# A change to a kernel

A Trainium2 kernel in Tile for eight cores. Each change is traced through the code before it is run; then its result is given, and at the end why.

## The inputs

From the reference program:

~~~python
D_MODEL = 1024
BATCH = 1
SEQ = 1024
DEPTH = 1
GLA_HEADS = 4
GLA_DK = D_MODEL // 2
GLA_DV = D_MODEL
GLA_HK = GLA_DK // GLA_HEADS
GLA_HV = GLA_DV // GLA_HEADS
GLA_RANK = 16
GLA_TAU = 16.0
GLA_CHUNK = 64
SB_HEADS = 8
SB_WIDTH = D_MODEL
SB_HD = SB_WIDTH // SB_HEADS
SB_BLOCK = 128
N_BRANCH = 2
EPS = 1e-6
SPLIT_SIZES = [GLA_DK, GLA_DK, GLA_DV, GLA_DV, GLA_RANK,
               SB_WIDTH, SB_WIDTH, SB_WIDTH, SB_WIDTH, N_BRANCH * D_MODEL]
SPLIT_IDX = [int(v) for v in np.cumsum(SPLIT_SIZES)[:-1]]
IN_COLS = int(sum(SPLIT_SIZES))
kernel_name = "gla_stickbreaking_gated_hybrid"
_drawn_inputs = setup_float32
def setup_float32(seed: int = 0) -> dict:
    key = jax.random.key(0)
    ks = jax.random.split(key, 12)
    f = jnp.float32
    x = jax.random.normal(ks[0], (BATCH, SEQ, D_MODEL), f)
    norm_g = 1.0 + 0.02 * jax.random.normal(ks[1], (D_MODEL,), f)
    w_in = jax.random.normal(ks[2], (D_MODEL, IN_COLS), f) * D_MODEL ** -0.5
    w_dec_up = jax.random.normal(ks[3], (GLA_RANK, GLA_DK), f) * GLA_RANK ** -0.5
    b_dec = 0.1 * jax.random.normal(ks[4], (GLA_DK,), f)
    gla_norm_g = 1.0 + 0.02 * jax.random.normal(ks[5], (GLA_HV,), f)
    w_pa = jax.random.normal(ks[6], (GLA_DV, D_MODEL), f) * GLA_DV ** -0.5
    w_pb = jax.random.normal(ks[7], (SB_WIDTH, D_MODEL), f) * SB_WIDTH ** -0.5
    b_gate = 0.01 * jax.random.normal(ks[8], (N_BRANCH * D_MODEL,), f)
    w_o = jax.random.normal(ks[9], (D_MODEL, D_MODEL), f) * D_MODEL ** -0.5
    final_g = 1.0 + 0.02 * jax.random.normal(ks[10], (D_MODEL,), f)
    return {"x": x, "norm_g": norm_g, "w_in": w_in, "w_dec_up": w_dec_up, "b_dec": b_dec,
            "gla_norm_g": gla_norm_g, "w_pa": w_pa, "w_pb": w_pb, "b_gate": b_gate,
            "w_o": w_o, "final_g": final_g}
def setup_float32(seed=0):
    import zlib
    import numpy as np
    out = dict(_drawn_inputs(seed))
    spreads = {}
    factors = {'norm_g': 3.724, 'b_dec': 4.247, 'gla_norm_g': 23.771, 'b_gate': 27.805, 'final_g': 8.518}
    for name, (base, spread) in spreads.items():
        noise = np.random.default_rng([zlib.crc32(name.encode()), seed]).standard_normal(out[name].shape)
        drawn = base * np.exp(spread * noise) if base else spread * noise
        out[name] = __import__('jax').numpy.asarray(drawn.astype(out[name].dtype))
    for name, factor in factors.items():
        out[name] = (out[name] * factor).astype(out[name].dtype)
    return out
def setup_inputs():
    return {k: jnp.asarray(v).astype(jnp.bfloat16) for k, v in setup_float32(0).items()}
~~~

## The kernel

This version passes the check below.

~~~python
import contextlib
import math
import numpy as np
import concourse.bass as bass
import concourse.tile as tile
from concourse import mybir
from concourse.libnrt import PhysicalAddress, get_dma_mask_from_physical, logical_to_physical_core_id
AF = mybir.ActivationFunctionType
ALU = mybir.AluOpType
BF = mybir.dt.bfloat16
F32 = mybir.dt.float32
EPS = 1e-6
GROUPS = [list(range(8))]
def input_shard_spec():
    return {}
def rev(ap):
    dims = [list(d) for d in ap.ap]
    step, n = dims[-1]
    dims[-1] = [-step, n]
    return bass.AP(ap.tensor, ap.offset + step * (n - 1), dims)
def engines_for(src, dsts, n):
    used = {}
    load = [0] * 16
    order = sorted(dsts, key=lambda d: bin(get_dma_mask_from_physical(src, d)).count("1"))
    for d in order:
        legal = [e for e in range(16) if get_dma_mask_from_physical(src, d) >> e & 1]
        pick = sorted(legal, key=lambda e: (load[e], e))[:n]
        for e in pick:
            load[e] += 1
        used[d] = sum(1 << e for e in pick)
    return used
def kernel(tc, ins, outs):
    nc = tc.nc
    x, w_in = ins["x"], ins["w_in"]
    out = outs[0]
    x2d = x[0]
    OFF_GQ, OFF_GV, OFF_GG, OFF_RK = 0, 1024, 2048, 3072
    OFF_SQ, OFF_SK, OFF_SV, OFF_SG, OFF_M = 3088, 4112, 5136, 6160, 7184
    SC = 128.0 ** -0.5
    def wcols(start, n):
        return w_in[:, bass.ds(start, n)].rearrange("(k p) c -> p k c", p=128)
    with (
        tc.sbuf_pool(name="const", bufs=1) as cp,
        tc.sbuf_pool(name="work", bufs=2) as wk,
        tc.psum_pool(name="ps", bufs=1) as ps,
        contextlib.ExitStack() as es,
    ):
        xall = cp.tile([128, 8, 1024], BF, name="xall", tag="big")
        wsq = cp.tile([128, 8, 128], BF, name="wsq", tag="wsq")
        wsk = cp.tile([128, 8, 128], BF, name="wsk", tag="wsk")
        wsg = cp.tile([128, 8, 128], BF, name="wsg", tag="wsg")
        wgx = cp.tile([128, 8, 128], BF, name="wgx", tag="wgx")
        wgg = cp.tile([128, 8, 128], BF, name="wgg", tag="wgg")
        wn = cp.tile([128, 8, 256], BF, name="wn")
        wrk = cp.tile([128, 8, 16], BF, name="wrk")
        wma = cp.tile([128, 8, 1024], BF, name="wma", tag="wma")
        wmb = cp.tile([128, 8, 1024], BF, name="wmb")
        wpa = cp.tile([128, 8, 1024], BF, name="wpa")
        wpb = cp.tile([128, 8, 1024], BF, name="wpb")
        gn8 = cp.tile([8, 128], BF, name="gn8")
        gng = cp.tile([128, 1], BF, name="gng")
        bgate = cp.tile([128, 16], BF, name="bgate")
        fg = cp.tile([128, 1024], BF, name="fg")
        wdec = cp.tile([17, 128], BF, name="wdec")
        xown = cp.tile([128, 1024], BF, name="xown")
        u = cp.tile([128, 8, 1024], BF, name="u")
        nat = cp.tile([128, 8, 256], BF, name="nat")
        gx = cp.tile([128, 1024], BF, name="gx", tag="gx")
        gx2 = cp.tile([128, 2, 1024], BF, name="gx2")
        rgla = cp.tile([128, 8, 129], BF, name="rgla")
        rsb = cp.tile([128, 8, 128], BF, name="rsb")
        es.enter_context(tc.manual_schedule(engines={
            mybir.EngineType.SP, mybir.EngineType.PE, mybir.EngineType.Activation, mybir.EngineType.DVE, mybir.EngineType.Pool}))
        nc.scalar.preload_act_table_set("natural_log_exp_and_others")
        def ld(out_, in_):
            nc.sync.dma_start(out=out_, in_=in_)
        for k in range(8):
            nc.sync.dma_start_transpose(out=xall[:, k, :], in_=x2d[:, k * 128:(k + 1) * 128])
        nc.gpsimd.dma_start(out=gn8[:], in_=ins["norm_g"][:].rearrange("(k p) -> k p", p=128))
        ident = cp.tile([128, 128], BF, name="ident")
        nc.gpsimd.memset(ident[:], 0.0)
        nc.gpsimd.affine_select(out=ident[:], in_=ident[:], compare_op=ALU.not_equal, fill=1.0,
                                base=0, pattern=[[-1, 128]], channel_multiplier=1)
        pp, pa = nc.gpsimd.partition_id(), nc.scalar.partition_id()
        def wpart(eng, w, col, k0, k1):
            eng.dma_start(out=w[:, k0:k1, :], in_=w_in[k0 * 128:k1 * 128, bass.ds(col, 128)].rearrange("(k p) c -> p k c", p=128))
        def w3(eng, p, k0, k1):
            wpart(eng, wsq, p * 128 + OFF_SQ, k0, k1)
            wpart(eng, wsk, p * 128 + OFF_SK, k0, k1)
            wpart(eng, wgx, (p >> 1) * 128 + (p & 1) * 512 + OFF_GQ, k0, k1)
        w3(nc.scalar, pa, 0, 2)
        w3(nc.gpsimd, pp, 2, 4)
        w3(nc.gpsimd, pp, 4, 6)
        w3(nc.gpsimd, pp, 6, 8)
        ld(wrk[:], wcols(OFF_RK, 16))
        pid = nc.partition_id(engines=[mybir.EngineType.SP, mybir.EngineType.Pool])
        hid = nc.s_assert_within(pid >> 1, 0, 3, skip_runtime_bounds_check_because="partition id is below 8")
        par = pid & 1
        table = np.zeros((2, 128, 2), np.float32)
        table[0, :, 0], table[0, :, 1] = -1.0 / 16, math.log(SC)
        table[1, :, 0], table[1, :, 1] = 1.0 / 16, 0.0
        esl = cp.tile([128, 2], F32, name="esl")
        ld(wdec[0:16, :], ins["w_dec_up"][:, bass.ds(hid * 128, 128)])
        ld(wdec[16:17, :], ins["b_dec"][bass.ds(hid * 128, 128)].unsqueeze(0))
        ld(wn[:, :, 0:128], wcols(pid * 128 + OFF_SV, 128))
        ld(wn[:, :, 128:256], wcols(pid * 128 + OFF_GV, 128))
        ld(esl[:], nc.inline_tensor(table, name="esltab")[bass.ds(par, 1)].rearrange("a p c -> (a p) c"))
        ld(wgg[:], wcols(pid * 128 + OFF_GG, 128))
        ld(wsg[:], wcols(pid * 128 + OFF_SG, 128))
        ld(gng[:], ins["gla_norm_g"][bass.ds(par * 128, 128)].unsqueeze(1))
        ld(bgate[:], ins["b_gate"][:].rearrange("(b p) -> p b", p=128))
        def big(dst, src2d, h):
            ld(dst[:, h * 2:h * 2 + 2, :], src2d[h * 256:h * 256 + 256, :].rearrange("(k p) c -> p k c", p=128))
        wm_a, wm_b = w_in[:, OFF_M:OFF_M + 1024], w_in[:, OFF_M + 1024:OFF_M + 2048]
        big(wma, wm_a, 0)
        cmask = cp.tile([128, 128], F32, name="cmask")
        zmask = cp.tile([128, 1024], BF, name="zmask")
        ones = cp.tile([128, 128], BF, name="ones")
        neghalf = cp.tile([128, 8], F32, name="neghalf")
        epsb = cp.tile([128, 1], F32, name="epsb")
        tri = cp.tile([128, 128], BF, name="tri")
        rkT = cp.tile([17, 1024], BF, name="rkT")
        nc.gpsimd.memset(ones[:], 1.0)
        nc.gpsimd.memset(epsb[:], EPS)
        nc.gpsimd.memset(rkT[:], 1.0)
        nc.gpsimd.memset(tri[:], 1.0)
        nc.gpsimd.affine_select(out=tri[:], in_=tri[:], compare_op=ALU.is_ge, fill=0.0,
                                base=0, pattern=[[1, 128]], channel_multiplier=-1)
        nc.gpsimd.memset(tri[0:64, 64:128], 0.0)
        nc.gpsimd.memset(zmask[:], 0.0)
        nc.gpsimd.affine_select(out=zmask[:, 896:1024], in_=zmask[:, 896:1024], compare_op=ALU.is_gt, fill=1.0,
                                base=0, pattern=[[-1, 128]], channel_multiplier=1)
        nc.gpsimd.memset(cmask[:], 1.0)
        nc.gpsimd.affine_select(out=cmask[:], in_=cmask[:], compare_op=ALU.is_ge, fill=0.0,
                                base=0, pattern=[[1, 128]], channel_multiplier=-1)
        nc.gpsimd.memset(neghalf[:], -0.5)
        def tile_ps(tag, bufs=None):
            return ps.tile([128, 512], F32, tag=tag, bufs=bufs or {"mm": 2, "z": 2, "tp": 1, "o": 1, "gg": 2}[tag], name=tag)
        def mm_ps():
            return tile_ps("mm", 2)
        def gg_ps():
            return tile_ps("gg", 2)
        yall = cp.tile([128, 8, 1024], BF, name="yall", tag="big")
        cc = es.enter_context(tc.collective(replica_groups=GROUPS, shared_outs=[gx2[:], rgla[:], rsb[:], yall[:]], sems=11))
        s_gx, s_gla, s_sb, *s_y = cc.sems
        warm = wk.tile([128, 512], BF, name="warm", tag="gl")
        nc.vector.memset(warm[:], 0.0)
        pw = tile_ps("tp", 1)
        for _ in range(6):
            nc.tensor.matmul(pw[:], lhsT=warm[:, 0:128], rhs=warm[:], start=True, stop=True)
        gnf = cp.tile([128, 8], F32, name="gnf")
        prk = gg_ps()
        pgn = ps.tile([128, 8], BF, tag="gg", bufs=2, name="pgn")
        nc.tensor.transpose(pgn[:], gn8[:], ident[0:8, 0:8])
        nc.tensor.matmul(pw[:], lhsT=warm[:, 0:128], rhs=warm[:], start=True, stop=True)
        nc.vector.tensor_copy(gnf[:], pgn[:])
        pq = [mm_ps() for g in range(2)]
        pk = [tile_ps("z") for g in range(2)]
        pgx = [tile_ps(t) for t in ("tp", "o")]
        sqs, accs = [], []
        def add_sq(k):
            if k == 0:
                accs.append(sqs[0])
                return
            an = wk.tile([128, 1024], BF, name="acc", tag="A", bufs=2)
            nc.vector.tensor_tensor(out=an[:], in0=accs[-1][:], in1=sqs[k][:], op=ALU.add)
            accs.append(an)
        qT = cp.tile([128, 1024], BF, name="qT")
        kT = cp.tile([128, 1024], BF, name="kT")
        def acc_mm(w, p, k):
            for g in range(2):
                nc.tensor.matmul(p[g][:], lhsT=w[:, k, :], rhs=u[:, k, g * 512:(g + 1) * 512],
                                 start=(k == 0), stop=(k == 7))
        def rank_mm(k):
            if k == 0:
                nc.tensor.matmul(prk[:, 0:128], lhsT=warm[:, 0:128], rhs=warm[:, 0:128], start=True, stop=False)
            for i in range(8):
                nc.tensor.matmul(prk[:, i * 16:(i + 1) * 16], lhsT=u[:, k, i * 128:(i + 1) * 128], rhs=wrk[:, k, :],
                                 start=False, stop=(k == 7 and i == 7))
        for k in range(8):
            sq = wk.tile([128, 1024], BF, name="sq", tag=("sm", "PB")[k % 2])
            nc.scalar.activation(out=sq[:], in_=xall[:, k, :], func=AF.Square)
            sqs.append(sq)
            for sl in ((slice(0, 512), slice(512, 1024)) if k == 0 else (slice(0, 1024),)):
                nc.vector.tensor_scalar(out=u[:, k, sl], in0=xall[:, k, sl], scalar1=gnf[:, k:k + 1], scalar2=None, op0=ALU.mult)
            if k > 0:
                add_sq(k - 1)
            acc_mm(wsq, pq, k)
            acc_mm(wsk, pk, k)
            if k > 0:
                acc_mm(wgx, pgx, k - 1)
            if k > 5:
                for j in range(3 * k - 18, 3 * k - 15):
                    rank_mm(j)
        def nat_mm(i, p, which=3):
            for j in [i] * (which & 1) + [i + 1] * (which >> 1):
                for k in range(8):
                    nc.tensor.matmul(p[:, (j - i) * 256:(j - i) * 256 + 256], lhsT=u[:, k, j * 128:(j + 1) * 128], rhs=wn[:, k, :],
                                     start=(k == 0), stop=(k == 7))
        def nat_ev(j, p, eng):
            pj = p[:, (j & 1) * 256:(j & 1) * 256 + 256]
            if eng is nc.vector:
                nc.vector.tensor_scalar(out=nat[:, j, :], in0=pj, scalar1=rcol[:, j:j + 1], scalar2=None, op0=ALU.mult)
            else:
                nc.scalar.activation(out=nat[:, j, :], in_=pj, func=AF.Copy, scale=rcol[:, j:j + 1])
        add_sq(7)
        acc = accs[-1]
        nc.vector.tensor_copy(qT[:, 0:512], pq[0][:])
        rcol = cp.tile([128, 8], F32, name="rcol")
        rbc = cp.tile([128, 1024], F32, name="rbc")
        rbl = cp.tile([128, 1024], F32, name="rbl", tag="f4")
        def pbb(g):
            pb = gg_ps()
            nc.tensor.matmul(pb[:], lhsT=ones[:], rhs=acc[:, g * 512:(g + 1) * 512], start=True, stop=True)
            sl = slice(g * 512, (g + 1) * 512)
            nc.scalar.activation(out=rbl[:, sl], in_=pb[:], func=AF.Ln, scale=1.0 / 1024, bias=epsb[:])
        rank_mm(6)
        rank_mm(7)
        pss = prk[:, 128:136]
        for i in range(8):
            nc.tensor.matmul(pss[:, i:i + 1], lhsT=acc[:, i * 128:(i + 1) * 128], rhs=ones[:, 0:1], start=True, stop=True)
        nc.scalar.activation(out=rcol[:], in_=pss, func=AF.Ln, scale=1.0 / 1024, bias=epsb[:])
        nc.scalar.activation(out=rcol[:], in_=rcol[:], func=AF.Exp, scale=-0.5)
        rkn = cp.tile([128, 8, 16], BF, name="rkn")
        nc.vector.tensor_tensor(out=rkn[:], in0=prk[:, 0:128].rearrange("p (a b) -> p a b", a=8),
                                in1=rcol[:].unsqueeze(2).to_broadcast([128, 8, 16]), op=ALU.mult)
        pbb(0)
        acc_mm(wgx, pgx, 7)
        nc.scalar.activation(out=qT[:, 512:1024], in_=pq[1][:], func=AF.Copy)
        pn0 = mm_ps()
        nat_mm(0, pn0, 1)
        pbb(1)
        for g in range(2):
            sl = slice(g * 512, (g + 1) * 512)
            nc.scalar.activation(out=rbc[:, sl], in_=rbl[:, sl], func=AF.Exp, scale=-0.5)
        nc.scalar.preload_act_table_set("softplus")
        rq = cp.tile([128, 2, 8], F32, name="rq")
        nc.gpsimd.tensor_scalar(out=rq[:, 1, :], in0=rcol[:], scalar1=-SC, scalar2=None, op0=ALU.mult)
        spb = cp.tile([128, 8, 128], BF, name="spb", tag="sp")
        tpr = ps.tile([128, 8, 128], BF, tag="gg", bufs=2, name="tpr")
        for i in range(8):
            nc.tensor.transpose(tpr[0:16, i, :], rkn[:, i, :], ident[:])
        for g in range(2):
            nc.vector.tensor_copy(rkT[0:16, g * 512:(g + 1) * 512], tpr[0:16, g * 4:g * 4 + 4, :].rearrange("p a b -> p (a b)"))
        nat_mm(0, pn0, 2)
        for g in range(2):
            pd = gg_ps()
            for c in range(4):
                i = g * 4 + c
                nc.tensor.matmul(pd[:, c * 128:(c + 1) * 128], lhsT=rkT[:, i * 128:(i + 1) * 128], rhs=wdec[:], start=True, stop=True)
            nc.scalar.activation(out=spb[:, g * 4:g * 4 + 4, :], in_=pd[:].rearrange("p (a b) -> p a b", a=4), func=AF.Softplus, scale=-1.0)
        nc.scalar.preload_act_table_set("natural_log_exp_and_others")
        pgs = wk.tile([128, 1024], F32, name="pgs", tag="sm")
        for g in range(2):
            sl = slice(g * 512, (g + 1) * 512)
            nc.vector.tensor_tensor(out=kT[:, sl], in0=pk[g][:], in1=rbc[:, sl], op=ALU.mult)
        for g in range(2):
            sl = slice(g * 512, (g + 1) * 512)
            nc.vector.tensor_tensor(out=pgs[:, sl], in0=pgx[g][:], in1=rbc[:, sl], op=ALU.mult)
        pn2 = mm_ps()
        nat_mm(2, pn2, 1)
        E = cp.tile([128, 1024], F32, name="E", tag="f4")
        Pl = cp.tile([128, 8, 2], F32, name="Pl")
        pbc = []
        for g in range(2):
            pb = gg_ps()
            for c in range(4):
                nc.tensor.matmul(pb[:, c * 128:(c + 1) * 128], lhsT=spb[:, g * 4 + c, :], rhs=tri[:], start=True, stop=True)
            pbc.append(pb)
        nat_ev(0, pn0, nc.vector)
        nat_ev(1, pn0, nc.vector)
        for g in range(2):
            sl = slice(g * 512, (g + 1) * 512)
            nc.scalar.activation(out=E[:, sl], in_=pbc[g][:], func=AF.Exp, scale=esl[:, 0:1], bias=esl[:, 1:2])
            nc.vector.tensor_tensor(out=gx[:, sl], in0=pgs[:, sl], in1=E[:, sl], op=ALU.mult)
        for g in range(2):
            nc.scalar.activation(out=Pl[:, g * 4:g * 4 + 4, :], in_=pbc[g][:].rearrange("p (a c b) -> p a c b", c=2, b=64)[:, :, :, 63],
                                 func=AF.Exp, scale=-1.0 / 16)
        nc.scalar.preload_act_table_set("sigmoid_and_others")
        Pe, Po = Pl[:, :, 0:1], Pl[:, :, 1:2]
        hown = cp.tile([128, 8, 128], BF, name="hown")
        own = bass.ds(pid * 128, 128)
        nc.gpsimd.tensor_tensor(out=hown[:], in0=u[:, :, own], in1=rbc[:, own].unsqueeze(1).to_broadcast([128, 8, 128]), op=ALU.mult)
        gngf = cp.tile([128, 1], F32, name="gngf")
        nc.gpsimd.tensor_copy(gngf[:], gng[:])
        bgf = cp.tile([128, 16], F32, name="bgf")
        nc.gpsimd.tensor_copy(bgf[:], bgate[:])
        PeP = cp.tile([128, 8], F32, name="PeP")
        nc.gpsimd.tensor_tensor(out=PeP[:], in0=Pl[:, :, 0], in1=Pl[:, :, 1], op=ALU.mult)
        def proj(w, g, tag="mm"):
            p = tile_ps(tag)
            for k in range(8):
                nc.tensor.matmul(p[:], lhsT=w[:, k, :], rhs=u[:, k, g * 512:(g + 1) * 512],
                                 start=(k == 0), stop=(k == 7))
            return p
        def send(*sends):
            for arm in tc.SwitchCoreId([mybir.EngineType.Pool], n=128):
                rank = arm.logical % 8
                base = arm.logical - rank
                for sem, items_of, n in sends:
                    items = items_of(rank)
                    if not items:
                        continue
                    phys = [logical_to_physical_core_id(base + d, arm.node_id_4, trn_type="TRN2") for d, _, _ in items]
                    masks = engines_for(int(arm) % 128, phys, n)
                    trs = []
                    for (d, o, i), ph in zip(items, phys):
                        pa = PhysicalAddress.from_phys(ph, node_id=arm.node_id_4)
                        trs.append(bass.RemoteDMATransfer(
                            dma_engine_mask=masks[ph], src=bass.Src(i),
                            dst=bass.Dst(o, rid=pa.rid, pnc=pa.pnc, write_sem=sem.sem)))
                    cc.remote_dma_fused(trs)
        send((s_gx, lambda r: [(r & 6, gx2[:, r & 1, :], gx[:]), (r | 1, gx2[:, r & 1, :], gx[:])], 8))
        cc.wait_inc(s_gx, 16, acquire=[gx2[:]], expected_ns=2500)
        def hold(t, after):
            nc.gpsimd.tensor_copy(t, after)
        hold(wma[0:1, 2, 0:1], gx[0:1, 1023:1024])
        for h in range(1, 4):
            big(wma, wm_a, h)
        for h in range(4):
            big(wmb, wm_b, h)
        for h in range(4):
            big(wpa, ins["w_pa"], h)
        sgg = cp.tile([128, 1024], BF, name="sgg")
        ssg = cp.tile([128, 1024], BF, name="ssg")
        def gate_raw(p):
            gr = wk.tile([128, 512], BF, name="gr", tag="gr")
            nc.scalar.activation(out=gr[:], in_=p[:], func=AF.Copy)
            return gr
        def gate_gl(gr, g, eng=nc.gpsimd):
            gl = wk.tile([128, 512], BF, name="gl", tag="gl")
            eng.tensor_tensor(out=gl[:], in0=gr[:], in1=rbc[:, g * 512:(g + 1) * 512], op=ALU.mult)
            return gl
        def gate_sig(gl):
            sgt = wk.tile([128, 512], BF, name="sgt", tag="sgt")
            nc.scalar.activation(out=sgt[:], in_=gl[:], func=AF.Sigmoid)
            return sgt
        def gate_mul(dst, g, gl, sgt, eng=nc.gpsimd):
            eng.tensor_tensor(out=dst[:, g * 512:(g + 1) * 512], in0=gl[:], in1=sgt[:], op=ALU.mult)
        fillers = []
        def fill(cols):
            while fillers and cols > 0:
                c, f = fillers.pop(0)
                f()
                cols -= c
        def fill_gate(w, dst, g):
            box = []
            def one(k):
                if k == 0:
                    box.append(mm_ps())
                nc.tensor.matmul(box[0][:], lhsT=w[:, k, :], rhs=u[:, k, g * 512:(g + 1) * 512],
                                 start=(k == 0), stop=(k == 7))
            def done():
                box.append(gate_gl(gate_raw(box[0]), g) if g else gate_gl(box[0], g, nc.vector))
            def done2():
                gate_mul(dst, g, box[1], gate_sig(box[1]), nc.vector)
            fillers.extend((512, lambda k=k: one(k)) for k in range(8))
            fillers.append((0, done))
            return done2
        def fill_rows(w, rhs, q, done):
            box = []
            def one(c):
                if c == 0:
                    box.append(mm_ps())
                blk = (q * 4 + c) & 7
                for k in range(8):
                    nc.tensor.matmul(box[0][:, c * 128:(c + 1) * 128], lhsT=w[:, k, blk * 128:(blk + 1) * 128],
                                     rhs=rhs[:, k, :], start=(k == 0), stop=(k == 7))
            fillers.extend((1024, lambda c=c: one(c)) for c in range(4))
            fillers.append((0, lambda: done(box[0], q)))
        osb = cp.tile([128, 8, 128], BF, name="osb")
        sbst = {}
        PBs = [wk.tile([128, 1025], F32, name="PB", tag="PB") for _ in range(2)]
        for t in PBs:
            nc.gpsimd.memset(t[:, 1024:1025], 1.0)
        def sb_z(i):
            L = (i + 1) * 128
            il = slice(i * 128, (i + 1) * 128)
            sm = wk.tile([128, 1024], F32, name="sm", tag="sm")
            for c0 in range(0, L, 512):
                c1 = min(L, c0 + 512)
                z = tile_ps("z", 2)
                nc.tensor.matmul(z[:, 0:c1 - c0], lhsT=qT[:, il], rhs=kT[:, c0:c1], start=True, stop=True)
                nc.scalar.activation(out=sm[:, c0:c1], in_=z[:, 0:c1 - c0], func=AF.Sigmoid, scale=rq[:, 1, i:i + 1])
            sbst[i] = sm
        def sb_scan(i):
            L = (i + 1) * 128
            sm = sbst[i]
            nc.vector.tensor_tensor_scan(out=rev(PBs[i % 2][:, 1024 - L:1024]), data0=rev(sm[:, 0:L]), data1=rev(zmask[:, 1024 - L:1024]),
                                         initial=1.0, op0=ALU.mult, op1=ALU.max)
        def sb_a(i, m):
            L = (i + 1) * 128
            PB = PBs[i % 2]
            A = wk.tile([128, 1024], BF, name="A", tag="A")
            if m:
                nc.gpsimd.tensor_tensor(out=A[:, L - m:L], in0=PB[:, 1025 - m:1025], in1=PB[:, 1024 - m:1024], op=ALU.subtract)
            if L > m:
                nc.vector.tensor_tensor(out=A[:, 0:L - m], in0=PB[:, 1025 - L:1025 - m], in1=PB[:, 1024 - L:1024 - m], op=ALU.subtract)
            sbst[i] = A
        def sb_t(i):
            A = sbst[i]
            tag = {0: "gg", 2: "gg", 6: "mm"}.get(i, "tp")
            ta = ps.tile([128, 8, 128], BF, tag=tag, bufs=1 if tag == "tp" else 2, name="tp")
            for j in range(i + 1):
                nc.tensor.transpose(ta[:, j, :], A[:, j * 128:(j + 1) * 128], ident[:])
            AT = wk.tile([128, 8, 128], BF, name="AT")
            nc.scalar.activation(out=AT[:, 0:i + 1, :], in_=ta[:, 0:i + 1, :], func=AF.Copy)
            sbst[i] = AT
        ob = {}
        def sb_av(i):
            AT = sbst[i]
            if i % 4 == 3:
                ob[i // 4] = tile_ps("o", 1) if i > 3 else gg_ps()
            po = ob[i // 4]
            c = (i % 4) * 128
            for j in range(i + 1):
                nc.tensor.matmul(po[:, c:c + 128], lhsT=nat[:, j, 0:128], rhs=AT[:, j, :], start=(j == 0), stop=(j == i))
        def sb_o(h):
            nc.vector.tensor_tensor(out=osb[:, h * 4:h * 4 + 4, :], in0=ob[h][:, 0:512].rearrange("p (a t) -> p a t", a=4),
                                    in1=ssg[:, h * 512:(h + 1) * 512].rearrange("p (a t) -> p a t", a=4), op=ALU.mult)
        kt = cp.tile([128, 8, 2, 64], BF, name="kt")
        q2 = cp.tile([128, 8, 2, 64], BF, name="q2")
        kd = cp.tile([128, 8, 2, 64], BF, name="kd")
        qe, ke = gx2[:, 0, :], gx2[:, 1, :]
        ke4 = ke.rearrange("p (a c b) -> p a c b", c=2, b=64)
        qe4 = qe.rearrange("p (a c b) -> p a c b", c=2, b=64)
        ktf = kt[:].rearrange("p a c b -> p (a c b)")
        kdf = kd[:].rearrange("p a c b -> p (a c b)")
        q2f = q2[:].rearrange("p a c b -> p (a c b)")
        ogla = cp.tile([128, 8, 129], BF, name="ogla")
        at = cp.tile([128, 1024], BF, name="at", tag="wsq")
        ktn = cp.tile([128, 7, 128], BF, name="ktn", tag="wsk")
        Sb = cp.tile([128, 7, 128], BF, name="Sb", tag="wgx")
        Sf = cp.tile([128, 7, 128], F32, name="Sf", tag="sp")
        osq = cp.tile([128, 1024], BF, name="osq", tag="gx")
        hs = [slice(0, 4), slice(4, 8)]
        def gla_kt():
            for a in hs:
                nc.gpsimd.tensor_tensor(out=kt[:, a, 0, :], in0=ke4[:, a, 0, :], in1=Pe[:, a, :].to_broadcast([128, 4, 64]), op=ALU.mult)
            nc.scalar.activation(out=kt[:, :, 1, :], in_=ke4[:, :, 1, :], func=AF.Copy)
        def gla_kd():
            for a in hs:
                nc.gpsimd.tensor_tensor(out=kd[:, a], in0=kt[:, a], in1=Po[:, a, :].unsqueeze(2).to_broadcast([128, 4, 2, 64]), op=ALU.mult)
        def gla_q2():
            for a in hs:
                nc.gpsimd.tensor_tensor(out=q2[:, a, 1, :], in0=qe4[:, a, 1, :], in1=Pe[:, a, :].to_broadcast([128, 4, 64]), op=ALU.mult)
        def gla_attn():
            for h in range(2):
                pa = mm_ps()
                for c in range(4):
                    b = h * 4 + c
                    bl = slice(b * 128, (b + 1) * 128)
                    nc.tensor.matmul(pa[:, c * 128:c * 128 + 64], lhsT=ke[:, bl], rhs=qe[:, b * 128:b * 128 + 64], start=True, stop=True)
                    nc.tensor.matmul(pa[:, c * 128 + 64:c * 128 + 128], lhsT=ktf[:, bl], rhs=qe[:, b * 128 + 64:b * 128 + 128], start=True, stop=True)
                nc.vector.tensor_tensor(out=at[:, h * 512:(h + 1) * 512].rearrange("p (b t) -> p b t", b=4), in0=pa[:].rearrange("p (b t) -> p b t", b=4),
                                        in1=cmask[:].unsqueeze(1).to_broadcast([128, 4, 128]), op=ALU.mult)
        def gla_ktn():
            tk = ps.tile([128, 8, 128], BF, tag="tp", bufs=1, name="tp")
            for b in range(7):
                nc.tensor.transpose(tk[:, b, :], kdf[:, b * 128:(b + 1) * 128], ident[:])
            nc.scalar.activation(out=ktn[:], in_=tk[:, 0:7, :], func=AF.Copy)
        def gla_G():
            pG = [gg_ps(), gg_ps()]
            for b in range(7):
                nc.tensor.matmul(pG[b // 4][:, b % 4 * 128:b % 4 * 128 + 128], lhsT=ktn[:, b, :], rhs=nat[:, b, 128:256], start=True, stop=True)
            return pG
        def gla_S(pG):
            for b in range(7):
                Gb = pG[b // 4][:, b % 4 * 128:b % 4 * 128 + 128]
                if b == 0:
                    nc.vector.tensor_copy(Sf[:, 0, :], Gb)
                else:
                    nc.vector.scalar_tensor_tensor(out=Sf[:, b, :], in0=Sf[:, b - 1, :], scalar=PeP[:, b:b + 1],
                                                   in1=Gb, op0=ALU.mult, op1=ALU.add)
                if b == 3:
                    nc.gpsimd.tensor_copy(Sb[:, 0:4, :], Sf[:, 0:4, :])
            nc.gpsimd.tensor_copy(Sb[:, 4:7, :], Sf[:, 4:7, :])
        def gla_out():
            po = [gg_ps(), gg_ps()]
            for b in range(8):
                bl = slice(b * 128, (b + 1) * 128)
                pb = po[b // 4][:, b % 4 * 128:b % 4 * 128 + 128]
                nc.tensor.matmul(pb, lhsT=nat[:, b, 128:256], rhs=at[:, bl], start=True, stop=(b == 0))
                if b > 0:
                    nc.tensor.matmul(pb, lhsT=Sb[:, b - 1, :], rhs=q2f[:, bl], start=False, stop=True)
            return po
        def gla_og(po):
            og = []
            for h in range(2):
                og.append(wk.tile([128, 512], BF, name="og", tag="og"))
                nc.scalar.activation(out=og[h][:], in_=po[h][:], func=AF.Copy, scale=gngf[:])
            return og
        def gla_sq(po):
            for h in range(2):
                nc.scalar.activation(out=osq[:, h * 512:(h + 1) * 512], in_=po[h][:], func=AF.Square)
        def gla_ev(og, h, eng):
            hl = slice(h * 512, (h + 1) * 512)
            eng.tensor_tensor(out=ogla[:, h * 4:h * 4 + 4, 0:128], in0=og[h][:].rearrange("p (b t) -> p b t", b=4),
                              in1=sgg[:, hl].rearrange("p (b t) -> p b t", b=4), op=ALU.mult)
        def gla_ss():
            pso = tile_ps("z", 2)
            for b in range(8):
                nc.tensor.matmul(pso[:, b:b + 1], lhsT=osq[:, b * 128:(b + 1) * 128], rhs=ones[:, 0:1], start=True, stop=True)
            nc.vector.tensor_copy(ogla[:, :, 128], pso[:, 0:8])
        gates = cp.tile([128, 16, 128], BF, name="gates", tag="bc")
        def mg_done(p, q):
            for c in range(4):
                blk = q * 4 + c
                nc.scalar.activation(out=gates[:, blk, :], in_=p[:, c * 128:(c + 1) * 128], func=AF.Sigmoid,
                                     bias=bgf[:, blk:blk + 1])
        sb_z(7)
        nat_mm(2, pn2, 2)
        for j in (2, 3):
            nat_ev(j, pn2, nc.vector)
        p0 = proj(wgg, 0)
        p1 = proj(wgg, 1)
        sb_scan(7)
        gla_kt()
        gr0 = gate_raw(p0)
        sb_a(7, 0)
        sb_z(6)
        gr1 = gate_raw(p1)
        nc.scalar.activation(out=q2[:, :, 0, :], in_=qe4[:, :, 0, :], func=AF.Copy)
        gla_kd()
        gl0 = gate_gl(gr0, 0)
        sg0 = gate_sig(gl0)
        gl1 = gate_gl(gr1, 1)
        pn4, pn6 = gg_ps(), gg_ps()
        nat_mm(4, pn4)
        nat_mm(6, pn6, 1)
        sb_t(7)
        nat_ev(4, pn4, nc.scalar)
        nat_ev(5, pn4, nc.scalar)
        sb_scan(6)
        gla_attn()
        sb_z(5)
        nat_mm(6, pn6, 2)
        nat_ev(6, pn6, nc.scalar)
        nat_ev(7, pn6, nc.scalar)
        sb_a(6, 256)
        sb_scan(5)
        gla_ktn()
        gla_q2()
        gate_mul(sgg, 0, gl0, sg0)
        d2 = fill_gate(wsg, ssg, 1)
        d3 = fill_gate(wsg, ssg, 0)
        fill_rows(wma, hown, 0, mg_done)
        fill_rows(wma, hown, 1, mg_done)
        for q in (2, 3):
            fill_rows(wmb, hown, q, mg_done)
        fill(2048)
        sb_av(7)
        sb_t(6)
        pG = gla_G()
        sb_z(4)
        sb_a(5, 128)
        gla_S(pG)
        sb_scan(4)
        fill(1024)
        sb_t(5)
        sb_z(3)
        sg1 = gate_sig(gl1)
        gate_mul(sgg, 1, gl1, sg1)
        sb_a(4, 128)
        fill(512)
        sb_av(6)
        fill(512)
        sb_scan(3)
        fill(1024)
        po = gla_out()
        sb_z(2)
        sb_a(3, 0)
        fill(2048)
        sb_t(4)
        og = gla_og(po)
        gla_sq(po)
        gla_ev(og, 0, nc.gpsimd)
        sb_scan(2)
        sb_av(5)
        sb_a(2, 0)
        gla_ev(og, 1, nc.vector)
        sb_z(1)
        fill(1536)
        sb_t(3)
        fill(2048)
        gla_ss()
        send((s_gla, lambda r: [(d, rgla[:, r, :], ogla[:, d, :]) for d in range(8)], 2))
        cc.wait_inc(s_gla, 16, acquire=[rgla[:]], expected_ns=2500)
        hold(wpb[0:1, 0, 0:1], ogla[0:1, 7, 128:129])
        for h in range(4):
            big(wpb, ins["w_pb"], h)
        sb_av(4)
        sb_scan(1)
        sb_a(1, 0)
        d2()
        sb_o(1)
        fill(2048)
        sb_t(2)
        sb_z(0)
        fill(1024)
        sb_scan(0)
        sb_a(0, 0)
        d3()
        sb_av(3)
        fill(2560)
        sb_t(1)
        ss4 = cp.tile([128, 4], F32, name="ss4")
        nc.vector.tensor_reduce(out=ss4[:], in_=rgla[:, :, 128:129].rearrange("p (h c) o -> p h c o", c=2),
                                axis=mybir.AxisListType.XY, op=ALU.add)
        nc.vector.tensor_scalar(out=ss4[:], in0=ss4[:], scalar1=1.0 / 256, scalar2=EPS, op0=ALU.mult, op1=ALU.add)
        rn = cp.tile([128, 4], F32, name="rn")
        nc.gpsimd.tensor_tensor(out=rn[:], in0=ss4[:], in1=neghalf[:, 0:4], op=ALU.pow)
        rnh = cp.tile([128, 2, 4], BF, name="rnh")
        nc.gpsimd.tensor_copy(rnh[:, 0, :], rn[:])
        nc.gpsimd.tensor_tensor(out=rnh[:, 1, :], in0=rn[:], in1=rnh[:, 0, :], op=ALU.subtract)
        sb_av(2)
        fill(2560)
        sb_t(0)
        sb_av(1)
        prn = tile_ps("z", 2)
        for h4 in range(4):
            for part in range(2):
                nc.tensor.matmul(prn[:, h4 * 128:(h4 + 1) * 128], lhsT=rnh[:, part, h4:h4 + 1].to_broadcast([128, 128]), rhs=ident[:],
                                 start=(part == 0), stop=(part == 1))
        oa = cp.tile([128, 4, 2, 128], BF, name="oa", tag="oa")
        prn3 = prn[:].rearrange("p (h t) -> p h t", h=4)
        rg4 = rgla[:].rearrange("p (h c) f -> p h c f", c=2)
        for c in range(2):
            nc.vector.tensor_tensor(out=oa[:, :, c, :], in0=rg4[:, :, c, 0:128], in1=prn3, op=ALU.mult)
        fill(2560)
        sb_av(0)
        sb_o(0)
        wo = cp.tile([128, 8, 1024], BF, name="wo", tag="wma")
        send((s_sb, lambda r: [(d, rsb[:, r, :], osb[:, d, :]) for d in range(8)], 2))
        cc.wait_inc(s_sb, 16, acquire=[rsb[:]], expected_ns=2500)
        hold(wo[0:1, 0, 0:1], osb[0:1, 0, 0:1])
        ld(xown[:], x2d[bass.ds(pid * 128, 128), :])
        for h in range(4):
            big(wo, ins["w_o"], h)
        ld(fg[:], ins["final_g"][:].partition_broadcast(128))
        fill(1 << 20)
        oa8 = oa[:].rearrange("p h c t -> p (h c) t")
        ya = cp.tile([128, 8, 128], BF, name="ya", tag="ya")
        def ya_done(p, q):
            nc.vector.tensor_tensor(out=ya[:, q * 4:q * 4 + 4, :], in0=p[:].rearrange("p (a t) -> p a t", a=4),
                                    in1=gates[:, q * 4:q * 4 + 4, :], op=ALU.mult)
        mT = cp.tile([128, 8, 128], BF, name="mT", tag="wgg")
        def yb_done(p, q):
            yb = wk.tile([128, 4, 128], BF, name="yb", tag="sgt")
            nc.vector.tensor_tensor(out=yb[:], in0=p[:].rearrange("p (a t) -> p a t", a=4),
                                    in1=gates[:, 8 + q * 4:12 + q * 4, :], op=ALU.mult)
            nc.vector.tensor_tensor(out=mT[:, q * 4:q * 4 + 4, :], in0=yb[:], in1=ya[:, q * 4:q * 4 + 4, :], op=ALU.add)
        for q in range(2):
            fill_rows(wpa, oa8, q, ya_done)
        for q in range(2):
            fill_rows(wpb, rsb, q, yb_done)
        fill(1 << 20)
        nc.scalar.preload_act_table_set("natural_log_exp_and_others")
        fs = cp.tile([128, 3], F32, name="fs")
        fb = cp.tile([128, 2], F32, name="fb")
        sqj = wk.tile([128, 512], BF, name="sqj", tag="sgt")
        parts = [(0, 512), (512, 256), (768, 256)]
        p2 = [tile_ps("z"), gg_ps(), gg_ps()]
        nc.tensor.matmul(p2[2][:, 0:256], lhsT=ident[:], rhs=xown[:, 768:1024], start=True, stop=False)
        for kh in range(2):
            for (c, n), p in zip(parts, p2):
                for k in range(kh * 4, kh * 4 + 4):
                    nc.tensor.matmul(p[:, 0:n], lhsT=mT[:, k, :], rhs=wo[:, k, c:c + n], start=(k == 0 and c < 768), stop=(k == 7))
        xo = [wk.tile([128, 512], F32, name="xo", tag="sm") for _ in range(2)]
        for j in range(2):
            c, n = parts[j]
            nc.vector.tensor_tensor(out=xo[j][:, 0:n], in0=p2[j][:, 0:n], in1=xown[:, c:c + n], op=ALU.add)
            p2[j] = xo[j]
        nc.scalar.activation(out=sqj[:], in_=p2[0][:], func=AF.Square, scale=1.0 / 32, accum_out=fs[:, 0:1])
        sqk = wk.tile([128, 512], BF, name="sqk", tag="sgt")
        nc.vector.scalar_tensor_tensor(out=sqk[:, 0:256], in0=p2[1][:, 0:256], scalar=1.0 / 1024, in1=p2[1][:, 0:256],
                                       op0=ALU.mult, op1=ALU.mult, accum_out=fs[:, 1:2])
        nc.scalar.activation(out=sqj[:, 0:256], in_=p2[2][:, 0:256], func=AF.Square, scale=1.0 / 32, accum_out=fs[:, 2:3])
        xf = wk.tile([128, 512], F32, name="xf", tag="A")
        nc.vector.tensor_scalar(out=fb[:, 1:2], in0=fs[:, 0:1], scalar1=fs[:, 1:2], scalar2=EPS, op0=ALU.add, op1=ALU.add)
        nc.vector.tensor_tensor(out=xf[:, 0:256], in0=p2[1][:, 0:256], in1=fg[:, 512:768], op=ALU.mult)
        nc.vector.tensor_tensor(out=xf[:, 256:512], in0=p2[2][:, 0:256], in1=fg[:, 768:1024], op=ALU.mult)
        frs = cp.tile([128, 1], F32, name="frs")
        nc.scalar.activation(out=frs[:], in_=fs[:, 2:3], func=AF.Ln, bias=fb[:, 1:2])
        nc.scalar.activation(out=frs[:], in_=frs[:], func=AF.Exp, scale=-0.5)
        yo = cp.tile([128, 1024], BF, name="yo", tag="wsg")
        o3 = out[0].rearrange("(r p) f -> p r f", p=128)
        pieces = [(slice(p0, p0 + 64), slice(c, c + 256)) for c in range(0, 1024, 256) for p0 in (0, 64)]
        for j, (ps_, sl) in enumerate(pieces):
            c = sl.start
            if ps_.start == 0 and c < 512:
                nc.vector.scalar_tensor_tensor(out=yo[:, sl], in0=p2[0][:, sl], scalar=frs[:], in1=fg[:, sl], op0=ALU.mult, op1=ALU.mult)
            elif ps_.start == 0:
                nc.scalar.activation(out=yo[:, sl], in_=xf[:, c - 512:c - 256], func=AF.Copy, scale=frs[:])
        send(*[(s_y[j], lambda r, ps_=ps_, sl=sl: [(0, yall[ps_, r, sl], yo[ps_, sl])] if r else [], 8)
               for j, (ps_, sl) in enumerate(pieces)])
        with tc.If(pid == 0):
            for g in range(2):
                nc.sync.dma_start(out=o3[:, 0, g * 512:(g + 1) * 512], in_=yo[:, g * 512:(g + 1) * 512])
            for j, (ps_, sl) in enumerate(pieces):
                cc.wait_inc(s_y[j], 56, acquire=[yall[ps_, 1:8, sl]])
                nc.sync.dma_start(out=o3[ps_, 1:8, sl], in_=yall[ps_, 1:8, sl])
~~~

## The check

Each version is built for the chip and then run in the instruction-level simulator with its race detector on. The run must end, and the outputs must be finite and agree with the reference within bounds. A version can fail by a data race, a semaphore race, a deadlock, NaN or inf, wrong values, a read of memory that it has not written, or a refusal by the build. The simulator fills memory that was never written with NaN and refuses most reads of bytes that still belong to an earlier tile. Tile gives a tile its slot at its first write; tiles of one tag take their slots in the order in which the code first writes them, while other ready work may be reordered; a deadlock over slots is found when the kernel is built.

## Change 1, to the kernel above

~~~diff
--- before.py
+++ after.py
@@ -61,7 +61,7 @@
         gng = cp.tile([128, 1], BF, name="gng")
         bgate = cp.tile([128, 16], BF, name="bgate")
         fg = cp.tile([128, 1024], BF, name="fg")
-        wdec = cp.tile([17, 128], BF, name="wdec")
+        wdec = cp.tile([128, 128], BF, name="wdec")
         xown = cp.tile([128, 1024], BF, name="xown")
         u = cp.tile([128, 8, 1024], BF, name="u")
         nat = cp.tile([128, 8, 256], BF, name="nat")
@@ -100,11 +100,12 @@
         table[0, :, 0], table[0, :, 1] = -1.0 / 16, math.log(SC)
         table[1, :, 0], table[1, :, 1] = 1.0 / 16, 0.0
         esl = cp.tile([128, 2], F32, name="esl")
-        ld(wdec[0:16, :], ins["w_dec_up"][:, bass.ds(hid * 128, 128)])
-        ld(wdec[16:17, :], ins["b_dec"][bass.ds(hid * 128, 128)].unsqueeze(0))
         ld(wn[:, :, 0:128], wcols(pid * 128 + OFF_SV, 128))
         ld(wn[:, :, 128:256], wcols(pid * 128 + OFF_GV, 128))
         ld(esl[:], nc.inline_tensor(table, name="esltab")[bass.ds(par, 1)].rearrange("a p c -> (a p) c"))
+        for a in range(0, 128, 32):
+            ld(wdec[a:a + 16, :], ins["w_dec_up"][:, bass.ds(hid * 128, 128)])
+            ld(wdec[a + 16:a + 17, :], ins["b_dec"][bass.ds(hid * 128, 128)].unsqueeze(0))
         ld(wgg[:], wcols(pid * 128 + OFF_GG, 128))
         ld(wsg[:], wcols(pid * 128 + OFF_SG, 128))
         ld(gng[:], ins["gla_norm_g"][bass.ds(par * 128, 128)].unsqueeze(1))
@@ -119,10 +120,11 @@
         neghalf = cp.tile([128, 8], F32, name="neghalf")
         epsb = cp.tile([128, 1], F32, name="epsb")
         tri = cp.tile([128, 128], BF, name="tri")
-        rkT = cp.tile([17, 1024], BF, name="rkT")
+        rkn = cp.tile([128, 8, 32], BF, name="rkn")
+        rkT = cp.tile([128, 2, 128], BF, name="rkT")
         nc.gpsimd.memset(ones[:], 1.0)
         nc.gpsimd.memset(epsb[:], EPS)
-        nc.gpsimd.memset(rkT[:], 1.0)
+        nc.gpsimd.memset(rkn[:], 1.0)
         nc.gpsimd.memset(tri[:], 1.0)
         nc.gpsimd.affine_select(out=tri[:], in_=tri[:], compare_op=ALU.is_ge, fill=0.0,
                                 base=0, pattern=[[1, 128]], channel_multiplier=-1)
@@ -221,8 +223,7 @@
             nc.tensor.matmul(pss[:, i:i + 1], lhsT=acc[:, i * 128:(i + 1) * 128], rhs=ones[:, 0:1], start=True, stop=True)
         nc.scalar.activation(out=rcol[:], in_=pss, func=AF.Ln, scale=1.0 / 1024, bias=epsb[:])
         nc.scalar.activation(out=rcol[:], in_=rcol[:], func=AF.Exp, scale=-0.5)
-        rkn = cp.tile([128, 8, 16], BF, name="rkn")
-        nc.vector.tensor_tensor(out=rkn[:], in0=prk[:, 0:128].rearrange("p (a b) -> p a b", a=8),
+        nc.vector.tensor_tensor(out=rkn[:, :, 0:16], in0=prk[:, 0:128].rearrange("p (a b) -> p a b", a=8),
                                 in1=rcol[:].unsqueeze(2).to_broadcast([128, 8, 16]), op=ALU.mult)
         pbb(0)
         acc_mm(wgx, pgx, 7)
@@ -237,17 +238,16 @@
         rq = cp.tile([128, 2, 8], F32, name="rq")
         nc.gpsimd.tensor_scalar(out=rq[:, 1, :], in0=rcol[:], scalar1=-SC, scalar2=None, op0=ALU.mult)
         spb = cp.tile([128, 8, 128], BF, name="spb", tag="sp")
-        tpr = ps.tile([128, 8, 128], BF, tag="gg", bufs=2, name="tpr")
-        for i in range(8):
-            nc.tensor.transpose(tpr[0:16, i, :], rkn[:, i, :], ident[:])
-        for g in range(2):
-            nc.vector.tensor_copy(rkT[0:16, g * 512:(g + 1) * 512], tpr[0:16, g * 4:g * 4 + 4, :].rearrange("p a b -> p (a b)"))
+        tpr = ps.tile([128, 2, 128], BF, tag="gg", bufs=2, name="tpr")
+        for h in range(2):
+            nc.tensor.transpose(tpr[:, h, :], rkn[:, h * 4:h * 4 + 4, :].rearrange("p a b -> p (a b)"), ident[:])
+        nc.vector.tensor_copy(rkT[:], tpr[:])
         nat_mm(0, pn0, 2)
         for g in range(2):
             pd = gg_ps()
             for c in range(4):
                 i = g * 4 + c
-                nc.tensor.matmul(pd[:, c * 128:(c + 1) * 128], lhsT=rkT[:, i * 128:(i + 1) * 128], rhs=wdec[:], start=True, stop=True)
+                nc.tensor.matmul(pd[:, c * 128:(c + 1) * 128], lhsT=rkT[c * 32:c * 32 + 17, g, :], rhs=wdec[c * 32:c * 32 + 17, :], start=True, stop=True)
             nc.scalar.activation(out=spb[:, g * 4:g * 4 + 4, :], in_=pd[:].rearrange("p (a b) -> p a b", a=4), func=AF.Softplus, scale=-1.0)
         nc.scalar.preload_act_table_set("natural_log_exp_and_others")
         pgs = wk.tile([128, 1024], F32, name="pgs", tag="sm")
~~~

### Trace

1. The hunks, in order.
   - `wdec` grows from 17 to 128 partitions, with the same 256 bytes per partition.
   - The two `wdec` loads become eight on the SP queue, placed after the `wn` and `esl` loads. They write rows a..a+15 and row a+16 for a = 0, 32, 64, 96.
   - `rkn` moves earlier and becomes `[128, 8, 32]`. `rkT` becomes `[128, 2, 128]`. The Pool memset to 1.0 moves from `rkT` to `rkn`.
   - The rank scaling now writes `rkn[:, :, 0:16]`.
   - Eight transposes become two, into `tpr` `[128, 2, 128]` (tag "gg"), and two copies become one.
   - The decay matmul reads `rkT[c * 32:c * 32 + 17, g, :]` and the same rows of `wdec`. Its output columns in `pd` are unchanged.

2. Space. `rkn` grows from 256 to 512 bytes per partition. `rkT` falls from 2048 to 512 bytes. `wdec` keeps its 256 bytes. The net change is a drop of about 1.25 KiB, so no space question arises.

3. Who writes the `wdec` rows that are read? For c = 0 the matmul reads rows 0..16. The loads with a = 0 write 0..15 and 16. For c = 1 it reads 32..48, and a = 32 writes 32..47 and 48. For c = 3 it reads 96..112, and a = 96 writes 96..111 and 112. Rows 17..31, 49..63, 81..95 and 113..127 stay unwritten, but `c * 32 + 17` ends each slice just before them. No unwritten row is read. The loads write disjoint rows, and Tile gives the matmuls their waits on the DMAs.

4. Does the bias row still get its 1.0? `nc.gpsimd.memset(rkn[:], 1.0)` fills all 32 columns of each of the 8 blocks. The Vector write then replaces columns 0..15, so columns 16..31 stay 1.0. This write follows the memset on another engine, over the same tile, and Tile tracks that write-after-write.
   For h = 0 the transpose input is `rkn[:, 0:4, :]` flattened to 128 columns. Column a*32 + r is rank r of token block a. After the transpose, partition a*32 + r holds it, and partition a*32 + 16 holds 1.0.
   For h = 1 the blocks are 4..7. The matmul with g = 1, c = 2 uses i = 6, and `rkT[64:81, 1, :]` is block 4 + 2 = 6. The index matches.

5. PSUM for `tpr`. Two bf16 transposes write 128 columns each, 256 bytes apiece, 512 bytes in one bank. Each run has unit step, even length and a 4-byte start, so the pairs stay aligned. Both use all 128 rows, so they are not separate row tiles. `nc.vector.tensor_copy(rkT[:], tpr[:])` reads all 256 columns, all of them written. `rkT` no longer has a memset, but this copy covers it whole.

6. Tag "gg". The order of first writes stays pb of `pbb(0)`, pb of `pbb(1)`, `tpr`, `pd` for g = 0, `pd` for g = 1. `tpr` is released by the single copy, and the two `pbb` tiles by their Ln activations. Nothing in this order makes a holder depend on a later tile, so no slot cycle is seen.

7. Are the matmul operands legal? For c = 0..3 both operands start at partition 0, 32, 64, 96, with K = 17 and M = 128. The Trainium skill's TensorE page allows row positions at those four starts, taken from where `lhsT` and `rhs` start in SBUF. The output starts at PSUM partition 0 and spans 128 partitions. The shapes match: `lhsT` [17, 128], `rhs` [17, 128], output [128, 128] fp32.

8. What do the four starts mean for the array? K = 17 fits one 32-row strip, so c = 0, 1, 2, 3 sit in row tiles 0, 32, 64, 96. In the version before, every `lhsT=rkT[:, i * 128:(i + 1) * 128]` started at partition 0, one row tile for all four matmuls. Now neighbouring matmuls use different row groups, and the TensorE page states that such matmuls run concurrently in the array, with starts about 4 ns apart.

9. Where do they write? `pd = gg_ps()` is one tile of 512 fp32, that is 2048 bytes, exactly one bank. For g = 0: c = 0 writes columns 0..127, c = 1 writes 128..255, c = 2 writes 256..383, c = 3 writes 384..511, each on partitions 0..127, so in all four quadrants. The columns are disjoint, but is that enough?
   The Trainium skill's PSUM page says that different row tiles may not access one bank at the same time, that software must synchronise them, and that two TensorE writes from different row tiles into one bank and quadrant were measured to raise the collision error at 4 or more fp32 columns per matmul. Here each has 128 columns.

10. Does anything order them? The code between c and c + 1 is only the loop `for c in range(4):`. No instruction reads `pd` until the Softplus activation after the loop. Tile puts no semaphore between two TensorE writes of one tile; it leaves them in queue order, which suffices inside one row tile but not across row tiles in one bank. In-order starts and ends do not separate the streams: c = 1 begins streaming while c = 0 is still writing. Neither the c = 0/1 pair nor the later ones are closed. For g = 1 the same four row tiles meet in the second `pd` bank.

11. Could `start=True` matter too? Each matmul is a complete group of its own with disjoint columns, so clearing the bank's bits harms no partial sum. This is no second fault. The pairing of c = 3 in g = 0 with c = 0 in g = 1 lands in two different banks and is harmless.

12. Remaining places. The eight small SP loads delay `wgg`, `wsg` and what follows, in time only. `rkn` is allocated before its memset, and its old declaration is gone. `pss = prk[:, 128:136]` is untouched.

13. Weighing. Values, indices, written bytes and space all hold. What remains is the unordered writing of one PSUM bank by matmuls in four row tiles. It arises in the first trip, at c = 0 and c = 1 of g = 0, ahead of any output. It is expected that the race check reports a PSUM bank conflict there. The doubt is whether the check counts writes of row tiles within TensorE.

Verdict before the run: it fails with a data race (chance of passing: 14 in 100).

### Result

The version failed with a data race.

~~~text
concourse.bass_interp.WorkerRaceCondition: Worker process crashed during simulation: 1 (exit code 1), 2 (exit code 1), 3 (exit code 1), 4 (exit code 1), 5 (exit code 1), 6 (exit code 1), 7 (exit code 1), 8 (exit code 1)
Worker 1 raised bass_rust.PsumBankConflict: PSUM bank conflict (core 0): PE WRITE(gg_431) and the earlier PE WRITE(gg_431) both use PSUM bank 1, partitions 0-31, and nothing orders them: the earlier instruction is PE instruction #300 and engine PE is only synchronized with PE instructions through #282. PSUM collision: two Tensor Engine matmuls from different row tiles (stationary operands at SBUF partitions 0 and 32, tiling mode 32x128) write the same PSUM bank quadrant (partitions 0-127 and 0-127) without ordering. The PE array runs different row tiles of one tiling mode concurrently; on trn2 [cut]
Prior Instruction I-432 :  PE Matmult wait:S[DMAHW0_88]>=48 out=[dt.float32@gg_431_set:[[512, 128], [1, 128]]] in=[dt.bfloat16@wdec_119_set:[[128, 17], [1, 128]], dt.bfloat16@rkT_189_set:[[256, 17], [1, 128]]] start_tensor_calc=True stop_tensor_calc=True tile_size=(32, 128) tile_position=(0, 0) ldweights=False  update:S[PE_88]++1 layer=timed_kernel
Current Instruction I-433 :  PE Matmult wait:S[DMAHW1_88]>=48 out=[dt.float32@gg_431_set+128:[[512, 128], [1, 128]]] in=[dt.bfloat16@wdec_119_set+4096:[[128, 17], [1, 128]], dt.bfloat16@rkT_189_set+8192:[[256, 17], [1, 128]]] start_tensor_calc=True stop_tensor_calc=True tile_size=(32, 128) tile_position=(32, 0) ldweights=False  update:S[PE_88]++1 layer=timed_kernel
Prior Instruction Traceback:
File "kernel.py", line 250, in kernel
nc.tensor.matmul(pd[:, c * 128:(c + 1) * 128], lhsT=rkT[c * 32:c * 32 + 17, g, :], rhs=wdec[c * 32:c * 32 + 17, :], start=True, stop=True)
~~~

## Trying a fix

Steps 9 and 10 found this fault: `gg_431` is `pd` for `g` = 0, PE writes I-432 and I-433 are `c` = 0 and 1, tile positions (0, 0) and (32, 0), in bank 1. The repair gives every write of `pd` one row tile.

~~~diff
--- before.py
+++ after.py
@@ -62,5 +62,5 @@
         bgate = cp.tile([128, 16], BF, name="bgate")
         fg = cp.tile([128, 1024], BF, name="fg")
-        wdec = cp.tile([128, 128], BF, name="wdec")
+        wdec = cp.tile([128, 4, 128], BF, name="wdec")
         xown = cp.tile([128, 1024], BF, name="xown")
         u = cp.tile([128, 8, 1024], BF, name="u")
@@ -82,4 +82,5 @@
         nc.gpsimd.affine_select(out=ident[:], in_=ident[:], compare_op=ALU.not_equal, fill=1.0,
                                 base=0, pattern=[[-1, 128]], channel_multiplier=1)
+        nc.gpsimd.memset(wdec[:], 0.0)
         pp, pa = nc.gpsimd.partition_id(), nc.scalar.partition_id()
         def wpart(eng, w, col, k0, k1):
@@ -105,6 +106,6 @@
         ld(esl[:], nc.inline_tensor(table, name="esltab")[bass.ds(par, 1)].rearrange("a p c -> (a p) c"))
         for a in range(0, 128, 32):
-            ld(wdec[a:a + 16, :], ins["w_dec_up"][:, bass.ds(hid * 128, 128)])
-            ld(wdec[a + 16:a + 17, :], ins["b_dec"][bass.ds(hid * 128, 128)].unsqueeze(0))
+            ld(wdec[a:a + 16, a // 32, :], ins["w_dec_up"][:, bass.ds(hid * 128, 128)])
+            ld(wdec[a + 16:a + 17, a // 32, :], ins["b_dec"][bass.ds(hid * 128, 128)].unsqueeze(0))
         ld(wgg[:], wcols(pid * 128 + OFF_GG, 128))
         ld(wsg[:], wcols(pid * 128 + OFF_SG, 128))
@@ -246,7 +247,5 @@
         for g in range(2):
             pd = gg_ps()
-            for c in range(4):
-                i = g * 4 + c
-                nc.tensor.matmul(pd[:, c * 128:(c + 1) * 128], lhsT=rkT[c * 32:c * 32 + 17, g, :], rhs=wdec[c * 32:c * 32 + 17, :], start=True, stop=True)
+            nc.tensor.matmul(pd[:], lhsT=rkT[:, g, :], rhs=wdec[:].rearrange("p a b -> p (a b)"), start=True, stop=True)
             nc.scalar.activation(out=spb[:, g * 4:g * 4 + 4, :], in_=pd[:].rearrange("p (a b) -> p a b", a=4), func=AF.Softplus, scale=-1.0)
         nc.scalar.preload_act_table_set("natural_log_exp_and_others")
~~~

A block-diagonal `wdec` lets one matmul with K = 128 fill each `pd` bank, so no second row tile writes there. Zeros cancel the other blocks and the finite padding in `rkT`. `wdec` grows by 768 bytes per partition, less than the change saved. The eight loads now follow an early Pool memset, which waits for no SP load. The remaining risk is a hidden fault or many DMA waits on the first matmul; both look small. Chance of passing: 90 in 100.

The patched version passed the check.

The pass confirms that no reported conflict is left and that the outputs agree with the reference; the patched version was not run on a chip. The patch cures the fault: one matmul, in one row tile, fills each `pd` bank. It gives up the four K = 17 matmuls in separate row groups, and the eight `wdec` loads now wait for a Pool memset. The packed transposes stay. No other printed place needs mending.

## Why change 1 failed

The Trainium skill's PSUM page gives the rule: different row tiles of one tiling mode may not write one bank and quadrant unordered, even at disjoint columns. Before the change every decay matmul started at partition 0, so queue order within one row tile sufficed. The fault is real on the chip too: that page measured such writes raising error 1004 at 4 or more fp32 columns per matmul; here there are 128.

The trace in hindsight. The forecast was right. Steps 8 to 10 decided it and hold: four row tiles, one 2048-byte bank, queue order only. The run also settles the doubt of step 13: the check does count writes of row tiles within TensorE.

Step 6 held: a slot deadlock is found when the kernel is built, and the failing version reached the simulator. Its values were not compared, because the run stopped at the conflict. The patched version keeps the packing of `rkn`, the two transposes and the single copy, and its pass bears out steps 4 and 5 there. The bias row in it still takes its 1.0 from the memset of `rkn`. The trace named no second fault, and none appeared.

To carry over. When matmuls take operands that start at different partitions among 0, 32, 64 and 96, check that no two of those row tiles, in one tiling mode, write the same PSUM bank and quadrant without an order between them, even at disjoint columns.
